# A change to a kernel

A Trainium2 kernel in raw Bass. Each change is traced through the code before it is run; then its result is given, and at the end why.

## The inputs

From the reference program:

~~~python
D_MODEL = 1024
BATCH = 1
SEQ = 512
DEPTH = 2
N_A_LAYERS = DEPTH // 2
N_B_LAYERS = DEPTH - N_A_LAYERS
CHUNK = 128
GMLP_WIDTH = 2 * D_MODEL
GMLP_GROUPS = 16
GMLP_GROUP_DIM = GMLP_WIDTH // GMLP_GROUPS
N_HEADS = 16
HEAD_DIM = D_MODEL // N_HEADS
Q_BLOCK = 128
FFN_HIDDEN = -(-8 * D_MODEL // (3 * 256)) * 256
EPS = 1e-6
DEPTH_2 = 1
D_PLE = 256
M_HEADS = 4
M_QK = 128
M_V = 256
M_WIDTH = M_HEADS * M_V
M_CHUNK = 64
CONV_W = 4
A_HEADS = 8
A_DH = 64
A_WIDTH = A_HEADS * A_DH
IDX_HEADS = 8
IDX_DH = 64
TOPK_MAX = 256
REL_BUCKETS = 32
REL_MAX_DIST = 128
D_MIX = M_WIDTH + A_WIDTH
PROJ_SIZES = [
    M_HEADS * M_QK,
    M_HEADS * M_QK,
    M_WIDTH,
    M_WIDTH,
    M_WIDTH,
    2 * M_HEADS,
    A_WIDTH,
    A_WIDTH,
    A_WIDTH,
    A_WIDTH,
    IDX_HEADS * IDX_DH,
    IDX_DH,
    IDX_HEADS,
]
PROJ_TOTAL = int(sum(PROJ_SIZES))
SPLIT_POINTS = [int(v) for v in np.cumsum(PROJ_SIZES)[:-1]]
_drawn_inputs = setup_inputs
def setup_inputs(seed=0):
    out = dict(first_inputs(seed))
    for name, value in second_inputs(seed + 1).items():
        if name != "x":
            out[name + "_2"] = value
    return out
def setup_inputs(seed=0):
    import zlib
    import numpy as np
    out = dict(_drawn_inputs(seed))
    spreads = {}
    factors = {'pre_mix_g': 2.991,
     'post_ffn_g': 2.735,
     'a_b_in': 8.0,
     'a_ln_g': 8.0,
     'a_ln_b': 48.082,
     'kv_ada_b': 7.92,
     'kv_norm_g': 3.852,
     'k_norm_g': 8.0,
     'b_q_norm_g': 6.575,
     'rel_bias_2': 3.218,
     'm_norm_2': 3.551}
    for name, (base, spread) in spreads.items():
        noise = np.random.default_rng([zlib.crc32(name.encode()), seed]).standard_normal(out[name].shape)
        drawn = base * np.exp(spread * noise) if base else spread * noise
        out[name] = __import__('jax').numpy.asarray(drawn.astype(out[name].dtype))
    for name, factor in factors.items():
        out[name] = (out[name] * factor).astype(out[name].dtype)
    return out
~~~

## The kernel

This version passes the check below. Parts that the changes do not touch are left out, as marked.

~~~python
from contextlib import ExitStack
import numpy as np
import concourse.bass as bass
from concourse import mybir
from concourse.alu_op_type import AluOpType as ALU
F32 = mybir.dt.float32
F32R = mybir.dt.float32r
ACT = mybir.ActivationFunctionType
ds = bass.ds
P = 128
T = 512
NB = T // P
# ... lines 13 to 19 left out
MH, MQK, MV = 4, 128, 256
# ... lines 21 to 29 left out
RING = 4
REL_BUCKETS, REL_MAX_DIST = 32, 128
# ... lines 32 to 34 left out
def distance_buckets():
# ... lines 36 to 38 left out
    scale = np.float32(np.log(REL_MAX_DIST / exact))
    large = exact + (np.log(ratio) / scale * np.float32(REL_BUCKETS - exact)).astype(np.int32)
    bucket = np.where(dist < exact, dist, np.minimum(large, REL_BUCKETS - 1))
    return (bucket[None, :] == np.arange(REL_BUCKETS)[:, None]).astype(np.float32)
class Stage:
    def __init__(self, name, iters, kchunks, reader, token_major=False, second=None):
# ... lines 45 to 50 left out
        self.groups = 2 * iters
STAGES = [
# ... lines 53 to 59 left out
    Stage("mo", 2, DC, "act"), Stage("mz", 2, DC, "act"), Stage("az", 1, DC, "act"),
    Stage("mix_out", 2, 12, "dve"), Stage("ple", 4, DC, "dve", second=DPLE // P),
]
def number_stages():
    unit = group = 0
    count = {"act": 0, "dve": 0}
    for s in STAGES:
        s.unit0, s.group0, s.read0 = unit, group, count[s.reader]
        unit += s.per_body * s.iters
        group += s.groups
        count[s.reader] += s.groups
        assert unit % RING == 0 and group % 2 == 0
    return {s.name: s for s in STAGES}
def build_program(nc, io):
    S = number_stages()
    ctx = ExitStack()
    with ctx:
# ... lines 77 to 80 left out
        def place(name, shape, dt=F32, at=None):
            size = int(np.prod(shape[1:])) * 4
            if at is None:
                at = cursor[0]
                cursor[0] += (size + 31) // 32 * 32
            return nc.alloc_sbuf_tensor_at(name, shape, dt, offset=at)
        K = 1024
        ring_at = cursor[0]
        raw = place("raw", [P, RING, KU, COLS])
        w_lo = place("w_lo", [P, RING, KU, COLS], F32R, at=ring_at)
        w_hi = place("w_hi", [P, RING, KU, COLS], F32R)
        xT = place("xT", [P, DC, T])
        h_at = cursor[0]
        hh = place("hh", [P, DC, T], F32R)
        hl = place("hl", [P, DC, T], F32R)
        y_h = place("y_h", [P, DC, T], at=h_at)
# ... lines 97 to 116 left out
        sq_sum = place("sq_sum", [P, T])
        rstd = place("rstd", [P, T])
# ... lines 119 to 131 left out
        ph = cursor[0]
# ... lines 133 to 137 left out
        y_lo = place("y_lo", [P, GC, T], F32R, at=h_at)
# ... lines 139 to 152 left out
        fx = {
# ... lines 154 to 156 left out
            "o": place("fox_o", [P, NB, D], at=h_at),
            "p": place("fox_p", [P, 2, 1280], at=h_at + 16 * K), "pT": place("fox_pT", [P, 1280], at=h_at + 26 * K),
        }
        gl_f = place("gl_f", [16, 5, T], at=ph + 83 * K)
        wf_raw = place("wf_raw", [P, DC, P], at=ph + 98 * K)
        wf_lo = place("wf_lo", [P, DC, P], F32R, at=ph + 98 * K)
        wf_hi = place("wf_hi", [P, DC, P], F32R, at=ph + 94 * K)
        og_hi = place("og_hi", [P, DC, T], F32R, at=ph)
        og_lo = place("og_lo", [P, DC, T], F32R, at=ph + 16 * K)
        y_fox = place("y_fox", [P, DC, T], at=ph + 32 * K)
        mq = place("mq", [P, MH, T], at=ph)
        mk = place("mk", [P, MH, T], at=ph + 8 * K)
        mv = place("mv", [P, NB, MH * MV], at=ph + 16 * K)
        ogate = place("ogate", [P, DC, T], at=ph + 34 * K)
        ixq = place("ixq", [P, 4, T], at=ph + 34 * K)
        ixk = place("ixk", [P, T], at=ph + 42 * K)
        aq = place("aq", [P, 4, T], at=ph + 50 * K)
        ak = place("ak", [P, 4, T], at=ph + 58 * K)
        av = place("av", [P, NB, AH * 64], at=ph + 66 * K)
        az = place("az", [P, 4, T], at=ph + 74 * K)
        dmask = place("dmask", [P, 1280], at=ph + 82 * K)
        score = place("score", [P, 1152], at=ph + 87 * K)
        p_in = place("p_in", [P, NB, DPLE], at=ph + 82 * K)
        XW = 264
        xw_raw = place("xw_raw", [P, DC, XW], at=ph)
        xw_lo = place("xw_lo", [P, DC, XW], F32R, at=ph)
        xw_hi = place("xw_hi", [P, DC, XW], F32R, at=ph + 87 * K)
# ... lines 184 to 190 stand in the diff
        dx = {
            "rb": place("dsa_rb", [P, 2, T], at=ph + 87 * K), "mb": place("dsa_mb", [P, 2, 1280], at=ph + 91 * K),
            "p": place("dsa_p", [P, 2, 1280], at=ph + 16 * K), "pT": place("dsa_pT", [P, 1280], at=ph + 26 * K),
            "qs": place("dsa_qs", [P, T], at=h_at), "ks": place("dsa_ks", [P, T], at=h_at + 2 * K),
            "o": place("dsa_o", [P, NB, AH * 64], at=h_at + 8 * K), "mask": dmask,
        }
        mix_hi = place("mix_hi", [P, 12, T], F32R, at=ph)
        mix_lo = place("mix_lo", [P, 12, T], F32R, at=ph + 50 * K)
        pt_hi = place("pt_hi", [P, 2, T], F32R, at=ph + 24 * K)
        pt_lo = place("pt_lo", [P, 2, T], F32R, at=ph + 28 * K)
        x_norm = place("x_norm", [P, DC, T], at=ph)
        x_out = place("x_out", [P, NB, D], at=ph + 16 * K)
        row_u = place("row_u", [AH, UROW], at=ph + 92 * K)
        one_hot = place("one_hot", [REL_BUCKETS, UROW], at=ph + 44 * K)
        acc = ctx.enter_context(nc.psum_tensor("acc", [P, 2, 2, T], F32))
        ms = ctx.enter_context(nc.psum_tensor("ms", [P, T], F32))
        ada_ps = ctx.enter_context(nc.psum_tensor("ada_ps", [P, T], F32))
        aux = ctx.enter_context(nc.psum_tensor("aux", [P, 2, T], F32))
        landed = [sem(f"w_landed{s}") for s in range(RING)]
        w_split_hi = sem("w_split_hi")
        w_split = sem("w_split")
        w_used = sem("w_used")
        acc_done = sem("acc_done")
        acc_read = {"act": sem("acc_read_act"), "dve": sem("acc_read_dve")}
        ada_landed = [sem("ada_landed0"), sem("ada_landed1")]
        par_in, x_landed, ws_in, b_in_in, q_bias_in, gates_in = (sem(n) for n in (
# ... lines 217 to 223 left out
        sq_added, ms_ready, std_ready, t_ready, h_hi, h_ready = (sem(n) for n in (
            "sq_added", "ms_ready", "std_ready", "t_ready", "h_hi", "h_ready"))
# ... lines 226 to 239 left out
        row_u_ready, dmask_ready, mz_ready, ogate_ready, fg_ready, em_ready = (sem(n) for n in (
            "row_u_ready", "dmask_ready", "mz_ready", "ogate_ready", "fg_ready", "em_ready"))
        mt_ps, mt_ready, m_staged, gb_ps, gb_ready, qk_ps = (sem(n) for n in (
            "mt_ps", "mt_ready", "m_staged", "gb_ps", "gb_ready", "qk_ps"))
        m_e_ready, m_s_ready, num_ps, r_ready, hm_sq, hm_ready = (sem(n) for n in (
            "m_e_ready", "m_s_ready", "num_ps", "r_ready", "hm_sq", "hm_ready"))
# ... lines 246 to 254 left out
        def times(eng, n, body, unroll=False):
# ... lines 256 to 261 left out
        def unit_no(st, i, j, x):
            return st.unit0 + i * st.per_body + (len(st.units[0]) if j else 0) + x
        def slot_of(st, i, j, x):
            n = unit_no(st, i if isinstance(i, int) else 0, j, x)
            return n % RING
        def load_unit(sp, st, src, i, j, x):
            n, s, (k0, nk) = unit_no(st, i, j, x), slot_of(st, i, j, x), st.units[j][x]
            sp.wait_ge(w_used, n + 1)
# ... lines 270 to 293 left out
        for name, c0 in (("ixq", O_IXQ), ("mqk", O_MQ), ("mv", O_MV), ("aqk", O_AQ), ("av", O_AV), ("mo", O_MO),
                         ("mz", O_MZ), ("az", O_AZ)):
            src_of[name] = columns(w2, c0, COLS)
        src_of["mix_out"] = columns(io["w_out_2"][0], 0, COLS)
# ... lines 298 to 304 left out
        for st in STAGES:
            st.landed0 = total
            total += 16 * st.dmas * st.per_body * st.iters // RING
        def landed_value(st, i, j, x):
            at = (len(st.units[0]) if j else 0) + x
            if isinstance(i, int):
                rounds = (i * st.per_body + at) // RING
            else:
                rounds = i * (st.per_body // RING) + at // RING
# ... lines 314 to 320 left out
        def load_group(sp, name, i, j):
            st = S[name]
            for x in range(len(st.units[j])):
                load_unit(sp, st, src_of[name], i, j, x)
        def load_stage(sp, name, ada=None, unroll=False, skip=0):
            st = S[name]
# ... lines 327 to 333 left out
            times(sp, st.iters, body, unroll or skip > 0 or st.per_body % RING != 0)
        CH = {"h0": 0, "y": 8, "h1": 24, "hkv": 32, "h2": 40, "og": 48, "h3": 56, "h4": 64, "mix": 72, "xg": 84, "pt": 92}
        def done(st, i, j):
            return unit_no(st, i, j, len(st.units[j]) - 1) + 1 + RING
# ... lines 338 to 357 left out
        def attention_pool(pool, a):
            pool.nop().then_inc(a["mb_ready"], 2)
# ... lines 360 to 370 left out
        def attention_act(act, a):
            act.nop().then_inc(a["pt_act"], 1)
# ... lines 373 to 376 left out
            def exps(h, e):
                act.wait_ge(a["sum_read"], h + 1)
                for b in range(NB):
                    act.wait_ge(a["lg_ready"], 4 * h + b + 9)
                    part = a["p"][:, e, OFF[b]:OFF[b] + WIDTH[b]]
                    act.activation(part, part, ACT.Exp, bias=negmax[:, e, b:b + 1], scale=-1.0,
# ... lines 383 to 409 left out
        def attention_pe(pe, a):
            pe.nop().then_inc(a["t_ps"], 6)
            pe.nop().then_inc(a["s_ps"], 1)
            pe.nop().then_inc(a["o_ps"], 1)
# ... lines 414 to 458 left out
        def attention_dve(dve, a, ending=None):
            dve.nop().then_inc(a["lg_ready"], 8)
            dve.nop().then_inc(a["pt_dve"], 2)
            dve.nop().then_inc(a["o_read"], 2)
            dve.nop().then_inc(a["sum_read"], 2)
# ... lines 464 to 499 left out
        def lead(eng, name, split, epilogue, following, unroll=False):
            st = S[name]
            def body(i):
                split(eng, st, i, 1)
                epilogue(st, i, 0)
                split(eng, st, i + 1, 0)
                epilogue(st, i, 1)
            times(eng, st.iters - 1, body, unroll or st.per_body % RING != 0)
            split(eng, st, st.iters - 1, 1)
            epilogue(st, st.iters - 1, 0)
            if following:
                split(eng, S[following], 0, 0)
            epilogue(st, st.iters - 1, 1)
        def split_hi(act, st, i, j):
# ... lines 514 to 523 left out
        def wait_sums(eng, st, i, j):
            eng.wait_ge(w_used, done(st, i, j))
# ... lines 526 to 530 left out
        def _(sp):
# ... lines 532 to 592 left out
            for name in ("mo", "mz", "az"):
                load_stage(sp, name)
            load_group(sp, "mix_out", 0, 0)
# ... lines 596 to 598 left out
            load_stage(sp, "mix_out", skip=1)
# ... lines 600 to 606 left out
        def _(act):
            act.nop().then_inc(acc_read["act"], 2)
# ... lines 609 to 616 left out
            def deviation(ev):
                act.wait_ge(ms_ready, ev + 1)
                act.activation(rstd[:], ms[:], ACT.Sqrt, bias=eps[:], scale=1.0 / D).then_inc(std_ready, 1)
            def hi_chunks(name, n, hi, t0=None):
                for k in range(n):
                    c = CH[name] + k
# ... lines 623 to 625 left out
            act.activation(c_act[:], par_b[:, 104:112], ACT.Silu).then_inc(c_ok, 1)
            squares_of_x(0, 0)
            deviation(0)
            split_hi(act, S["mlp_u"], 0, 0)
            hi_chunks("h0", DC, hh)
            def epi_u(st, i, j):
# ... lines 632 to 636 left out
                ins.then_inc(acc_read["act"], 1)
            lead(act, "mlp_u", split_hi, epi_u, "mlp_v")
# ... lines 639 to 642 left out
            lead(act, "mlp_v", split_hi, epi_v, "mlp_out")
# ... lines 644 to 646 left out
            def output_epilogue(ev, y):
                def epi(st, i, j):
# ... lines 649 to 651 left out
                    act.activation(y[:, 4 * i + 2 * j:4 * i + 2 * j + 2, :], sums(j), ACT.Copy).then_inc(acc_read["act"], 1)
                return epi
            lead(act, "mlp_out", split_hi, output_epilogue(1, y_mlp), "gu0", unroll=True)
# ... lines 655 to 657 left out
            hi_chunks("h1", DC, hh)
            def gu_epilogue(st, i, j):
                wait_sums(act, st, i, j)
                act.wait_ge(acc_read["dve"], st.read0 + 2 * i + j + 1)
                act.activation(tmp[:, j, :], sums(j)[:, 0, :], ACT.Silu).then_inc(sg_ready, 1)
            lead(act, "gu0", split_hi, gu_epilogue, "down0")
            lead(act, "down0", split_hi, output_epilogue(3, y_h), "k", unroll=True)
# ... lines 665 to 667 left out
            hi_chunks("hkv", DC, hh)
            def head_norm_epilogue(dst, c0):
                def epi(st, i, j):
# ... lines 671 to 677 left out
                    act.activation(dst[:, t:t + 2, :], sums(j), ACT.Copy).then_inc(acc_read["act"], 1)
# ... lines 679 to 683 left out
            def head_deviation(c):
                for m in range(2):
# ... lines 686 to 688 left out
                    act.activation(tmp[:, m, :], aux[:, m, :], ACT.Sqrt, bias=eps[:], scale=1.0 / DH).then_inc(hstd, 1)
            lead(act, "k", split_hi, head_norm_epilogue(k_fox, 0), "v", unroll=True)
            act.wait_ge(wf_in, 16)
            act.activation(wf_hi[:], wf_raw[:], ACT.Copy).then_inc(wf_split_hi, 1)
            def tokens_epilogue(dst):
                def epi(st, i, j):
                    wait_sums(act, st, i, j)
                    c = COLS * (2 * i + j)
                    act.activation(dst[:, :, c:c + COLS], sums_tok(j), ACT.Copy).then_inc(acc_read["act"], 1)
                return epi
            lead(act, "v", split_hi, tokens_epilogue(v_fox), "q", unroll=True)
            def log_sigmoid(parts, ab, n):
                act.wait_ge(ls_abs, n)
                act.activation(ab, ab, ACT.Exp, scale=-1.0)
                act.drain()
                act.activation(ab, ab, ACT.Ln, bias=1.0).then_inc(ls_log, 1)
            log_sigmoid(NH, gl_f[:, 1, :], 1)
            act.wait_ge(w_used, S["q"].unit0 + RING)
            hi_chunks("h2", DC, hh)
            lead(act, "q", split_hi, head_norm_epilogue(q_fox, 8), "gate", unroll=True)
            def func_epilogue(dst, func):
                def epi(st, i, j):
                    wait_sums(act, st, i, j)
                    t = 4 * i + 2 * j
                    act.activation(dst[:, t:t + 2, :], sums(j), func).then_inc(acc_read["act"], 1)
                return epi
            lead(act, "gate", split_hi, func_epilogue(gate, ACT.Sigmoid), "fox_out", unroll=True)
# ... lines 716 to 718 left out
            lead(act, "fox_out", split_hi, output_epilogue(5, y_fox), "gu1", unroll=True)
# ... lines 720 to 722 left out
            hi_chunks("h3", DC, hh)
            lead(act, "gu1", split_hi, gu_epilogue, "down1")
            lead(act, "down1", split_hi, output_epilogue(7, y_h), "ixq", unroll=True)
# ... lines 726 to 730 left out
            hi_chunks("h4", DC, hh)
            def scaled_epilogue(dst, scale):
                def epi(st, i, j):
                    wait_sums(act, st, i, j)
                    t = 4 * i + 2 * j
                    act.activation(dst[:, t:t + 2, :], sums(j), ACT.Copy, scale=scale).then_inc(acc_read["act"], 1)
                return epi
            lead(act, "ixq", split_hi, scaled_epilogue(ixq, 64.0 ** -0.5), "mqk", unroll=True)
            for n in range(3 * IH):
                w = WIDTH[1 + n // IH]
                act.wait_ge(ix_ps, n + 1)
                if n >= 4:
                    act.wait_ge(ix_added, n - 3)
                act.activation(tmp[:, n % 4, 0:w], aux[:, n % 2, 0:w], ACT.Relu).then_inc(ix_relu, 1)
            def conv_epilogue(st, i, j):
                wait_sums(act, st, i, j)
                t = 4 * i + 2 * j
                if t >= 2:
                    act.wait_ge(conv_ready, t)
                else:
                    act.wait_ge(xpad_zero, 1)
                act.activation(xpad[:, :, 3:3 + T], sums(j), ACT.Copy).then_inc(acc_read["act"], 1)
                act.drain().then_inc(xpad_ready, 1)
                for m in range(2):
                    dst = mq[:, t + m, :] if t + m < MH else mk[:, t + m - MH, :]
                    act.wait_ge(conv_ready, t + m + 1)
                    act.activation(dst, tmp[:, 2 + m, :], ACT.Silu).then_inc(conv_used, 1)
            lead(act, "mqk", split_hi, conv_epilogue, "mv", unroll=True)
            lead(act, "mv", split_hi, tokens_epilogue(mv), "aqk", unroll=True)
            def aqk_epilogue(st, i, j):
                wait_sums(act, st, i, j)
                t = 4 * i + 2 * j
                dst = aq[:, t:t + 2, :] if t < 4 else ak[:, t - 4:t - 2, :]
                act.activation(dst, sums(j), ACT.Copy, scale=64.0 ** -0.5 if t < 4 else 1.0).then_inc(acc_read["act"], 1)
            lead(act, "aqk", split_hi, aqk_epilogue, "av", unroll=True)
            lead(act, "av", split_hi, tokens_epilogue(av), "mo", unroll=True)
# ... lines 767 to 772 stand in the diff
                if t >= 2:
                    act.wait_ge(ogate_ready, t)
# ... lines 775 to 789 stand in the diff
                for s in range(NB):
                    bias = mt[:, 0, s, ds(h, 1)]
                    ins = act.activation(m_e[:, TOFF[s]:TOFF[s] + P], tmp[:, 1, s * P:(s + 1) * P], ACT.Exp, bias=bias)
                    if s < NB - 1:
                        ins = act.activation(m_e[:, TOFF[s] + P:TOFF[s] + TW[s]], tmp[:, 0, (s + 1) * P:T], ACT.Exp, bias=bias)
                ins.then_inc(m_e_ready, 1)
            def head_squares(h):
                act.wait_ge(r_ready, h + 1)
                for b in range(NB):
                    ins = act.activation(tmp[:, 2 + b // 2, (b % 2) * MV:(b % 2 + 1) * MV], aux[:, b // 2, (b % 2) * MV:(b % 2 + 1) * MV],
                                         ACT.Square, scale=m_stat[:, 1, ds(h, 1), b:b + 1].rearrange("p a b -> p (a b)"),
                                         accum_out=m_stat[:, 2, ds(h, 1), b:b + 1].rearrange("p a b -> p (a b)"))
                act.drain()
                act.nop().then_inc(hm_sq, 1)
            def mlstm_head(h):
                stage_head(h + 1)
                decays(h + 1)
# ... lines 807 to 813 stand in the diff
            act.activation(m_stat[:, 3], m_stat[:, 2], ACT.Sqrt, bias=eps[:], scale=1.0 / MV).then_inc(hm_std, 1)
            attention_act(act, dx)
            hi_chunks("mix", 12, mix_hi)
            def mix_epilogue(st, i, j):
                for m in range(2):
                    k = 4 * i + 2 * j + m
                    act.wait_ge(acc_read["dve"], st.read0 + 2 * i + j + 1 + 2)
                    act.activation(hh[:, k, :], xT[:, k, :], ACT.Copy).then_inc(h_hi, 1)
            lead(act, "mix_out", split_hi, mix_epilogue, "ple", unroll=True)
            hi_chunks("pt", 2, pt_hi, t0=84)
            def ple_epilogue(st, i, j):
                if j == 0:
                    wait_sums(act, st, i, j)
                    if i == 0:
                        act.wait_ge(h_ready, CH["pt"] + 2)
                    act.wait_ge(acc_read["dve"], st.read0 + 2 * i + 2)
                    act.activation(tmp[:, 0:2, :], sums(0), ACT.Sigmoid).then_inc(sg_ready, 1)
            lead(act, "ple", split_hi, ple_epilogue, None, unroll=True)
            squares_of_x(9, 40)
            deviation(9)
            for b in range(NB):
                act.wait_ge(ot_ps, b + 1)
                act.activation(x_out[:, b, :].rearrange("p (a n) -> p a n", a=2), acc[:, b % 2], ACT.Copy).then_inc(out_ready, 1)
        @block.gpsimd
        def _(pool):
            pool.memset(eps[:], EPS)
            pool.memset(ones[:], 1.0)
# ... lines 841 to 858 left out
            def zero_sum(ev):
                if ev:
                    pool.wait_ge(ms_ready, ev)
                pool.memset(sq_sum[:], 0.0)
                pool.drain()
            def add_square(ev, k):
                pool.wait_ge(sq_ready, 8 * ev + k + 1)
                pool.tensor_tensor(sq_sum[:], sq_sum[:], sq[:, k % 2, :], ALU.add)
# ... lines 867 to 871 left out
            def lo_chunks(name, n, hi, lo, src=None):
                for k in range(n):
                    c = CH[name] + k
                    pool.wait_ge(h_hi, c + 1)
                    x = tmp[:, c % 4, :] if src is None else src[:, k, :]
                    pool.tensor_tensor(lo[:, k, :], x, hi[:, k, :].bitcast(F32), ALU.subtract).then_inc(h_ready, 1)
# ... lines 878 to 883 left out
            split_lo(pool, S["mlp_u"], 0, 0)
            lo_chunks("h0", DC, hh, hl)
            lead(pool, "mlp_u", split_lo, nothing, "mlp_v")
            lead(pool, "mlp_v", split_lo, nothing, "mlp_out")
# ... lines 888 to 895 left out
            lead(pool, "mlp_out", split_lo, square_epilogue(1), "gu0", unroll=True)
            add_squares(2)
            lo_chunks("h1", DC, hh, hl)
            pool.nop().then_inc(act_ready, 2)
# ... lines 900 to 904 left out
            lead(pool, "gu0", split_lo, gu_epilogue, "down0")
            lead(pool, "down0", split_lo, square_epilogue(3), "k", unroll=True)
            add_squares(4)
            lo_chunks("hkv", DC, hh, hl)
# ... lines 909 to 914 left out
            lead(pool, "k", split_lo, nothing, "v", unroll=True)
            pool.wait_ge(wf_split_hi, 1)
            pool.tensor_tensor(wf_lo[:], wf_raw[:], wf_hi[:].bitcast(F32), ALU.subtract).then_inc(wf_split, 1)
            lead(pool, "v", split_lo, nothing, "q", unroll=True)
            lo_chunks("h2", DC, hh, hl)
            lead(pool, "q", split_lo, nothing, "gate", unroll=True)
            lead(pool, "gate", split_lo, nothing, "fox_out", unroll=True)
            attention_pool(pool, fx)
            lo_chunks("og", DC, og_hi, og_lo)
            lead(pool, "fox_out", split_lo, square_epilogue(5), "gu1", unroll=True)
            add_squares(6)
            lo_chunks("h3", DC, hh, hl)
            lead(pool, "gu1", split_lo, gu_epilogue, "down1")
            lead(pool, "down1", split_lo, square_epilogue(7), "ixq", unroll=True)
# ... lines 929 to 932 left out
            lo_chunks("h4", DC, hh, hl)
            for name, following in (("ixq", "mqk"), ("mqk", "mv"), ("mv", "aqk"), ("aqk", "av"), ("av", "mo"), ("mo", "mz")):
                lead(pool, name, split_lo, nothing, following, unroll=True)
# ... lines 936 to 940 left out
            lead(pool, "mz", split_lo, mz_epilogue, "az", unroll=True)
            lead(pool, "az", split_lo, nothing, "mix_out", unroll=True)
# ... lines 943 to 945 left out
            def mix_epilogue(st, i, j):
                for m in range(2):
                    k = 4 * i + 2 * j + m
                    pool.wait_ge(h_hi, CH["xg"] + k + 1)
                    pool.tensor_tensor(hl[:, k, :], xT[:, k, :], hh[:, k, :].bitcast(F32), ALU.subtract).then_inc(h_ready, 1)
            lead(pool, "mix_out", split_lo, mix_epilogue, "ple", unroll=True)
            lo_chunks("pt", 2, pt_hi, pt_lo)
            lead(pool, "ple", split_lo, nothing, None, unroll=True)
            add_squares(9)
        @block.tensor
        def _(pe):
            pe.nop().then_inc(w_used, RING)
# ... lines 958 to 961 left out
            def gemm(name, hi, lo, ready, ready0, after=None, unroll=False, second=None):
                st = S[name]
                before = STAGES[STAGES.index(st) - 1] if st.group0 else None
                def body(i):
                    for j in range(2):
                        pe.wait_ge(acc_read[st.reader], st.read0 + 2 * i + j + 1)
                        if before and before.reader != st.reader:
                            pe.wait_ge(acc_read[before.reader], before.read0 + before.groups + j + 1)
                        a_hi, a_lo, a_ready, a_ready0 = second if second and j else (hi, lo, ready, ready0)
                        kc = st.kchunks[j]
                        for x, (k0, nk) in enumerate(st.units[j]):
                            s = slot_of(st, i, j, x)
                            pe.wait_ge(w_split, unit_no(st, i, j, x) + 1)
                            pe.wait_ge(a_ready, a_ready0 + k0 + nk)
                            for kk in range(nk):
                                k = k0 + kk
                                if st.token_major:
                                    for b in range(NB):
                                        blk = slice(b * P, (b + 1) * P)
                                        wh, wl = w_hi[:, s, kk, :], w_lo[:, s, kk, :]
                                        ins = products(sums_tok(j)[:, b, :], ((a_hi[:, k, blk], wh), (a_hi[:, k, blk], wl), (a_lo[:, k, blk], wh)),
                                                       k == 0 and b % 2 == 0, k == kc - 1, True)
                                else:
                                    for m in range(2):
                                        col = slice(m * P, (m + 1) * P)
                                        wh, wl = w_hi[:, s, kk, col], w_lo[:, s, kk, col]
                                        ins = products(sums(j)[:, m, :], ((wh, a_hi[:, k, :]), (wh, a_lo[:, k, :]), (wl, a_hi[:, k, :])),
                                                       k == 0, k == kc - 1)
                            ins.then_inc(w_used, 1)
                        if after:
                            after(i, j)
                times(pe, st.iters, body, unroll or st.per_body % RING != 0)
# ... lines 994 to 1003 left out
            def mean_square(ev):
                pe.wait_ge(sq_added, 8 * ev + 8)
                pe.matmul(ms[:], ones[:], sq_sum[:], start=True, stop=True).then_inc(ms_ready, 1)
# ... lines 1007 to 1028 left out
            gemm("mlp_u", hh, hl, h_ready, CH["h0"], lambda i, j: ada_column(8 + 2 * i + j, j))
            gemm("mlp_v", hh, hl, h_ready, CH["h0"], lambda i, j: ada_column(16 + 2 * i + j, j))
# ... lines 1031 to 1047 left out
            gemm("mlp_out", y_hi, y_lo, h_ready, CH["y"], kv_columns, unroll=True)
            mean_square(1)
            mean_square(2)
            gemm("gu0", hh, hl, h_ready, CH["h1"], lambda i, j: ada_column(32 + 2 * i + j, j))
            gemm("down0", act_hi, act_lo, act_ready, 2, lambda i, j: ada_column(54 + j, j) if i == 0 else None, unroll=True)
# ... lines 1053 to 1063 left out
            gemm("k", hh, hl, h_ready, CH["hkv"], head_squares(0), unroll=True)
            pe.wait_ge(wf_split, 1)
            pe.wait_ge(hstd, 8)
            for k in range(DC):
                ins = products(aux[:, 0, :], ((wf_hi[:, k, :], hh[:, k, :]), (wf_hi[:, k, :], hl[:, k, :]), (wf_lo[:, k, :], hh[:, k, :])),
                               k == 0, k == DC - 1)
            ins.then_inc(f_ps, 1)
            gemm("v", hh, hl, h_ready, CH["hkv"], unroll=True)
            pe.wait_ge(f_read, 1)
            gemm("q", hh, hl, h_ready, CH["h2"], head_squares(8), unroll=True)
            gemm("gate", hh, hl, h_ready, CH["h2"], unroll=True)
            attention_pe(pe, fx)
            def to_features(src, n, done_sem, read_sem, c0, r0, scale=None):
                for k in range(n):
                    if c0 + k >= 2:
                        pe.wait_ge(read_sem, r0 + k - 1)
                    for b in range(NB):
                        dst, part = aux[:, k % 2, b * P:(b + 1) * P], src[:, b, k * P:(k + 1) * P]
                        if scale is None:
                            ins = pe.transpose(dst, part, ident[:])
                        else:
                            ins = pe.matmul(dst, part, scale(k, b), start=True, stop=True)
                    ins.then_inc(done_sem, 1)
            pe.wait_ge(fx["o_read"], NH + 2)
            to_features(fx["o"], DC, og_ps, t_ready, 0, CH["og"])
            gemm("fox_out", og_hi, og_lo, h_ready, CH["og"], unroll=True)
            mean_square(5)
            mean_square(6)
            gemm("gu1", hh, hl, h_ready, CH["h3"])
            gemm("down1", act_hi, act_lo, act_ready, FC + 2, unroll=True)
# ... lines 1094 to 1096 left out
            pe.wait_ge(h_ready, CH["h4"] + DC)
            for n in range(2):
                for k in range(DC):
                    wh, wl = xw_hi[:, k, n * P:(n + 1) * P], xw_lo[:, k, n * P:(n + 1) * P]
                    ins = products(aux[:, n, :], ((wh, hh[:, k, :]), (wh, hl[:, k, :]), (wl, hh[:, k, :])), k == 0, k == DC - 1)
            for b in range(NB):
                blk = slice(b * P, (b + 1) * P)
                for k in range(DC):
                    wh, wl = xw_hi[:, k, 256:264], xw_lo[:, k, 256:264]
                    ins = products(ms[:, b * IH:(b + 1) * IH], ((hh[:, k, blk], wh), (hh[:, k, blk], wl), (hl[:, k, blk], wh)),
                                   k == 0, k == DC - 1)
            ins.then_inc(xw_ps, 1)
            gemm("ixq", hh, hl, h_ready, CH["h4"], unroll=True)
            pe.wait_ge(xw_read, 1)
            pe.wait_ge(acc_read["act"], S["mqk"].read0 + 2)
            for n in range(3 * IH):
                b, h = 1 + n // IH, n % IH
                half = slice(64 * (h % 2), 64 * (h % 2) + 64)
                if n >= 2:
                    pe.wait_ge(ix_relu, n - 1)
                pe.matmul(aux[:, n % 2, 0:WIDTH[b]], ixq[half, h // 2, b * P:(b + 1) * P], ixk[half, 0:WIDTH[b]],
                          start=True, stop=True).then_inc(ix_ps, 1)
            gemm("mqk", hh, hl, h_ready, CH["h4"], unroll=True)
            pe.wait_ge(one_hot_in, 16)
            pe.wait_ge(gates_in, 64)
            pe.wait_ge(ix_relu, 3 * IH)
            pe.matmul(aux[0:AH, 0, :], rel[:], one_hot[:, 0:T], start=True, stop=True)
            pe.matmul(aux[0:AH, 1, 0:UROW - T], rel[:], one_hot[:, T:UROW], start=True, stop=True).then_inc(u_ps, 1)
            gemm("mv", hh, hl, h_ready, CH["h4"], unroll=True)
            gemm("aqk", hh, hl, h_ready, CH["h4"], unroll=True)
# ... lines 1127 to 1133 stand in the diff
                for b in range(NB):
                    c = (n * NB + b) * MH
# ... lines 1136 to 1146 stand in the diff
                                    start=True, stop=True)
                ins.then_inc(qk_ps, 1)
            def head_values(h, e):
                pe.wait_ge(m_s_ready, h + 2)
                pe.wait_ge(hm_ready, h + 1)
                pe.wait_ge(hm_sq, h + 1)
                for b in range(NB):
                    for s in range(b + 1):
                        w = m_s[:, e, TOFF[s] + (b - s) * P:TOFF[s] + (b - s + 1) * P]
# ... lines 1156 to 1170 stand in the diff
            pe.wait_ge(hm_ready, MH + 1)
            pe.wait_ge(hm_sq, MH + 1)
            attention_pe(pe, dx)
            pe.wait_ge(dx["o_read"], AH + 2)
            pe.wait_ge(m_diag_ready, 1)
            to_features(hm, 8, mix_t, t_ready, 0, CH["mix"], lambda k, b: m_diag[:, k * P // MV * NB + b, :])
            to_features(dx["o"], 4, mix_t, t_ready, 8, CH["mix"] + 8)
            gemm("mix_out", mix_hi, mix_lo, h_ready, CH["mix"])
            pe.wait_ge(p_landed, 16)
            for k in range(2):
                for b in range(NB):
                    ins = pe.transpose(aux[:, k, b * P:(b + 1) * P], p_in[:, b, k * P:(k + 1) * P], ident[:])
                ins.then_inc(p_t, 1)
            gemm("ple", hh, hl, h_ready, CH["xg"], second=(pt_hi, pt_lo, h_ready, CH["pt"]))
            mean_square(9)
            pe.wait_ge(xn_ready, DC)
            for b in range(NB):
                if b >= 2:
                    pe.wait_ge(out_ready, b - 1)
                for k in range(DC):
                    ins = pe.transpose(acc[:, b % 2, k // 4, (k % 4) * P:(k % 4 + 1) * P], x_norm[:, k, b * P:(b + 1) * P], ident[:])
                ins.then_inc(ot_ps, 1)
        @block.vector
        def _(dve):
            dve.nop().then_inc(acc_read["dve"], 2)
            dve.nop().then_inc(ada_used, 2)
            def ada_step(w_col, step, par, finish=True):
# ... lines 1198 to 1217 left out
            def inverse_deviation(ev):
                dve.wait_ge(std_ready, ev + 1)
                dve.reciprocal(rstd[:], rstd[:])
                dve.drain()
            def free_tmp(c):
                if c >= 4:
                    dve.wait_ge(h_ready, c - 3)
            def normed(name, gain, scale=None, shift=None):
                if scale is None:
                    col = gain
                else:
                    dve.scalar_tensor_tensor(scol[:], scale, 1.0, gain, ALU.add, ALU.mult)
                    col = scol[:]
                for k in range(0, DC, 2):
                    for m in range(2):
                        c = CH[name] + k + m
                        free_tmp(c)
                        dve.tensor_tensor(tmp[:, c % 4, :], xT[:, k + m, :], rstd[:], ALU.mult)
                    dve.drain()
                    for m in range(2):
                        c = CH[name] + k + m
# ... lines 1239 to 1241 left out
            def add_normed(y, gain, gate_col):
                dve.tensor_tensor(bcol[:], gate_col, gain, ALU.mult)
                for k in range(0, DC, 2):
                    for m in range(2):
                        dve.tensor_tensor(tmp[:, (k + m) % 4, :], y[:, k + m, :], rstd[:], ALU.mult)
# ... lines 1247 to 1272 left out
            times(dve, S["mlp_u"].iters, u_body)
            dve.wait_ge(b_in_in, 16)
            st = S["mlp_v"]
            def v_body(i):
                for j in range(2):
# ... lines 1278 to 1280 left out
                    dve.tensor_tensor(v[:, :, ds(c, COLS)], sums_tok(j), b_in[:, ds(c, COLS)].unsqueeze(1).broadcast_to([P, NB, COLS]),
                                      ALU.add).then_inc(acc_read["dve"], 1)
# ... lines 1283 to 1307 left out
            for g in range(16):
                c = CH["y"] + g
# ... lines 1310 to 1322 left out
            def feed_forward(name, l, ada=None):
                st = S[name]
                def body(i):
                    for j in range(2):
# ... lines 1327 to 1332 left out
                        dve.tensor_tensor(tmp[:, 2 + j, :], sums(j)[:, 1, :], tmp[:, j, :], ALU.mult).then_inc(acc_read["dve"], 1)
# ... lines 1334 to 1374 left out
            for k in range(DC):
                c = CH["og"] + k
# ... lines 1377 to 1387 left out
            normed("h4", par_b[:, 72:80])
# ... lines 1389 to 1422 left out
                dve.tensor_copy(work, part)
                dve.drain()
                def round8(i):
                    dve.max(best[:], work)
                    dve.drain()
                    dve.match_replace(work, best[:], work, TAKEN)
                    dve.drain()
                times(dve, TOPK // 8, round8)
                sel_part = dmask[:, OFF[b]:OFF[b] + WIDTH[b]]
                dve.tensor_tensor(sel_part, part, work, ALU.not_equal)
                dve.drain()
                dve.tensor_scalar(sel_part, sel_part, -NEG, NEG, ALU.mult, ALU.add)
                if b == 1:
                    dve.tensor_copy(dmask[:, 0:P], tri[:])
            dve.drain().then_inc(dmask_ready, 1)
            dve.nop().then_inc(ix_done, 1)
            dve.wait_ge(u_ps, 1)
            dve.tensor_copy(row_u[:, 0:T], aux[0:AH, 0, :])
            dve.tensor_copy(row_u[:, T:UROW], aux[0:AH, 1, 0:UROW - T])
            dve.drain().then_inc(row_u_ready, 1)
            dve.tensor_scalar(sq[0:MH, 0, :], sq[0:MH, 0, :], bgate[:, 0:1], None, ALU.add)
            dve.tensor_scalar(sq[0:MH, 1, :], sq[0:MH, 1, :], bgate[:, 1:2], None, ALU.add)
            dve.drain()
            log_forget(sq[0:MH, 1, :], sq_sum[0:MH, :], rstd[0:MH, :], sq[0:MH, 1, :], 2)
            dve.tensor_tensor(sq[0:MH, 0, :], sq[0:MH, 0, :], sq[0:MH, 1, :], ALU.subtract)
            dve.drain()
# ... lines 1449 to 1454 stand in the diff
            def head_decays(h):
                dve.wait_ge(gb_ps, h + 1)
                dve.wait_ge(m_e_ready, h + 1)
                dve.tensor_copy(tmp[:, 0, :], ms[:])
                dve.drain()
                dve.tensor_tensor(tmp[:, 1, :].rearrange("p (b t) -> p b t", b=NB), tmp[:, 0, :].rearrange("p (b t) -> p b t", b=NB),
                                  tri_t[:].unsqueeze(1).broadcast_to([P, NB, P]), ALU.add).then_inc(gb_ready, 1)
            def head_weights(h, e):
                dve.wait_ge(m_e_ready, h + 2)
                dve.wait_ge(qk_ps, h + 2)
                for s in range(NB):
                    ins = dve.tensor_tensor(m_s[:, e, TOFF[s]:TOFF[s] + TW[s]], bank(s)[:, 0:TW[s]], m_e[:, TOFF[s]:TOFF[s] + TW[s]], ALU.mult)
                ins.then_inc(m_s_ready, 1)
            def head_outputs(h):
                dve.wait_ge(num_ps, h + 2)
                den = m_stat[:, 0, ds(h, 1), :].rearrange("p a b -> p (a b)")
                dve.scalar_tensor_tensor(den, ada_ps[:, 0:NB], -1.0, mt[:, 1, :, ds(h, 1)].rearrange("p b a -> p (b a)"),
                                         ALU.mult, ALU.max)
                dve.drain()
                dve.tensor_tensor(den, den, ada_ps[:, 0:NB], ALU.max)
                dve.drain()
                dve.reciprocal(m_stat[:, 1, ds(h, 1), :].rearrange("p a b -> p (a b)"), den).then_inc(r_ready, 1)
# ... lines 1477 to 1483 stand in the diff
            head_decays(1)
            def mlstm_pair(i):
                head_weights(2 * i + 1, 1)
                head_outputs(2 * i)
                head_decays(2 * i + 2)
                head_weights(2 * i + 2, 0)
                head_outputs(2 * i + 1)
                head_decays(2 * i + 3)
            times(dve, MH // 2 - 1, mlstm_pair)
            head_weights(MH - 1, 1)
            head_outputs(MH - 2)
            head_outputs(MH - 1)
            def head_scales():
                dve.wait_ge(hm_std, 1)
                dve.reciprocal(m_stat[:, 4], m_stat[:, 3])
                dve.drain()
                dve.tensor_tensor(m_stat[:, 4], m_stat[:, 4], m_stat[:, 1], ALU.mult)
                dve.drain()
                dve.tensor_tensor(m_diag[:], ident[:].unsqueeze(1).broadcast_to([P, NB * MH, P]),
                                  m_stat[:, 4].rearrange("p h b -> p (h b)").unsqueeze(2).broadcast_to([P, NB * MH, P]), ALU.mult) \
                    .then_inc(m_diag_ready, 1)
            attention_dve(dve, dx, head_scales)
            for k in range(12):
                c = CH["mix"] + k
                free_tmp(c)
                dve.wait_ge(mix_t, k + 1)
# ... lines 1510 to 1512 left out
                else:
                    dve.tensor_tensor(tmp[:, c % 4, :], aux[:, k % 2, :], az[:, k - 8, :], ALU.mult).then_inc(t_ready, 1)
            st = S["mix_out"]
            for i in range(st.iters):
                for j in range(2):
                    wait_sums(dve, st, i, j)
                    t = 4 * i + 2 * j
                    dve.tensor_tensor(xT[:, t:t + 2, :], xT[:, t:t + 2, :], sums(j), ALU.add).then_inc(acc_read["dve"], 1)
            for k in range(2):
                dve.wait_ge(p_t, k + 1)
                c = CH["pt"] + k
                free_tmp(c)
                dve.tensor_copy(tmp[:, c % 4, :], aux[:, k, :]).then_inc(t_ready, 1)
            st = S["ple"]
            for i in range(st.iters):
                dve.wait_ge(sg_ready, 2 * FC + i + 1)
                dve.nop().then_inc(acc_read["dve"], 1)
                dve.drain()
                wait_sums(dve, st, i, 1)
                dve.tensor_tensor(tmp[:, 2:4, :], sums(1), tmp[:, 0:2, :], ALU.mult).then_inc(acc_read["dve"], 1)
# ... lines 1533 to 1536 left out
            for k in range(0, DC, 2):
                for m in range(2):
                    dve.tensor_tensor(x_norm[:, k + m, :], xT[:, k + m, :], rstd[:], ALU.mult)
# ... lines 1540 to 1562 left out
~~~

## The check

Each version is built for the chip and then run in the instruction-level simulator with its race detector on. The run must end, and the outputs must be finite and agree with the reference within bounds. A version can fail by a data race, a semaphore race, a deadlock, NaN or inf, wrong values, a read of memory that it has not written, or a refusal by the build. The simulator fills memory that was never written with NaN and refuses most reads of bytes that still belong to an earlier tile.

## Change 1, to the kernel above

~~~diff
--- before.py
+++ after.py
@@ -184,7 +184,7 @@
         xpad = place("xpad", [P, 2, 516], at=ph + 87 * K + 4608)
         m_diag = place("m_diag", [P, NB * MH, P], at=ph + 91 * K)
         mks = place("mks", [P, T], at=ph + 32 * K)
-        sel_h = place("sel_h", [MH, P], at=h_at)
+        sel_h = place("sel_h", [MH, P], at=ph + 101 * K)
         m_e = place("m_e", [P, 1280], at=h_at + K // 2)
         m_s = place("m_s", [P, 2, 1280], at=h_at + 5 * K + K // 2)
         hm = place("hm", [P, NB, MH * MV], at=h_at + 16 * K)
@@ -767,6 +767,9 @@
             act.wait_ge(ix_done, 1)
             act.wait_ge(row_u_ready, 1)
             lead(act, "mo", split_hi, func_epilogue(ogate, ACT.Sigmoid), "mz", unroll=True)
+            log_sigmoid(MH, sq_sum[0:MH, :], 2)
+            act.wait_ge(fg_ready, 1)
+            act.activation(rstd[0:MH, :], rstd[0:MH, :], ACT.Exp, scale=-1.0).then_inc(em_ready, 1)
             def mz_epilogue(st, i, j):
                 wait_sums(act, st, i, j)
                 t = 4 * i + 2 * j
@@ -775,15 +778,13 @@
                 act.activation(tmp[:, 2:4, :], sums(j), ACT.Silu).then_inc(acc_read["act"], 1)
                 act.drain().then_inc(mz_ready, 1)
             lead(act, "mz", split_hi, mz_epilogue, "az", unroll=True)
-            lead(act, "az", split_hi, func_epilogue(az, ACT.Silu), "mix_out", unroll=True)
-            log_sigmoid(MH, sq_sum[0:MH, :], 2)
-            act.wait_ge(fg_ready, 1)
-            act.activation(rstd[0:MH, :], rstd[0:MH, :], ACT.Exp, scale=-1.0).then_inc(em_ready, 1)
-            act.wait_ge(w_used, S["mix_out"].unit0 + RING)
             def stage_head(h):
                 act.wait_ge(qk_ps, h + 1)
                 act.activation(mks[:].unsqueeze(1), mk[:, ds(h, 1), :], ACT.Copy, scale=MQK ** -0.5).then_inc(m_staged, 1)
                 act.activation(sel_h[:].unsqueeze(1), sel[:, ds(h, 1), :], ACT.Copy).then_inc(m_staged, 1)
+            stage_head(0)
+            lead(act, "az", split_hi, func_epilogue(az, ACT.Silu), "mix_out", unroll=True)
+            act.wait_ge(w_used, S["mix_out"].unit0 + RING)
             def decays(h):
                 act.wait_ge(gb_ready, h + 2)
                 act.wait_ge(m_s_ready, h + 1)
@@ -807,7 +808,6 @@
                 head_squares(h)
             act.nop().then_inc(m_e_ready, 1)
             act.nop().then_inc(hm_sq, 1)
-            stage_head(0)
             decays(0)
             times(act, MH - 1, mlstm_head)
             head_squares(MH - 1)
@@ -1127,7 +1127,8 @@
             gemm("av", hh, hl, h_ready, CH["h4"], unroll=True)
             gemm("mo", hh, hl, h_ready, CH["h4"], unroll=True)
             gemm("mz", hh, hl, h_ready, CH["h4"], unroll=True)
-            gemm("az", hh, hl, h_ready, CH["h4"], unroll=True)
+            pe.nop().then_inc(qk_ps, 1)
+            pe.nop().then_inc(num_ps, 1)
             pe.wait_ge(em_ready, 1)
             pe.wait_ge(row_u_ready, 1)
             for n, src in enumerate((sq[0:MH, 0, :], rstd[0:MH, :])):
@@ -1136,11 +1137,14 @@
                     ins = pe.matmul(ada_ps[:, c:c + MH], src[:, b * P:(b + 1) * P], ident[0:MH, 0:MH], start=True, stop=True)
             ins.then_inc(mt_ps, 1)
             pe.wait_ge(mt_ready, 1)
-            pe.wait_ge(acc_read["act"], S["az"].read0 + S["az"].groups + 2)
-            def head_products(h):
+            def head_gates(h):
                 pe.wait_ge(m_staged, 2 * h + 2)
                 pe.wait_ge(gb_ready, h + 1)
                 pe.matmul(ms[:], sel_h[:], sq_sum[0:MH, :], start=True, stop=True).then_inc(gb_ps, 1)
+            head_gates(0)
+            gemm("az", hh, hl, h_ready, CH["h4"], unroll=True)
+            pe.wait_ge(acc_read["act"], S["az"].read0 + S["az"].groups + 2)
+            def head_products(h):
                 pe.wait_ge(m_s_ready, h + 1)
                 for s in range(NB):
                     ins = pe.matmul(bank(s)[:, 0:TW[s]], mks[:, s * P:(s + 1) * P], mq[:, ds(h, 1), s * P:T].rearrange("p a t -> p (a t)"),
@@ -1156,15 +1160,16 @@
                         pe.matmul(aux[:, b // 2, (b % 2) * MV:(b % 2 + 1) * MV], w, mv[:, s, ds(h * MV, MV)], start=s == 0, stop=s == b)
                         ins = pe.matmul(ada_ps[:, b:b + 1], w, ones[:, 0:1], start=s == 0, stop=s == b)
                 ins.then_inc(num_ps, 1)
-            pe.nop().then_inc(qk_ps, 1)
-            pe.nop().then_inc(num_ps, 1)
             head_products(0)
             def mlstm_pair(i):
+                head_gates(2 * i + 1)
                 head_products(2 * i + 1)
                 head_values(2 * i, 0)
+                head_gates(2 * i + 2)
                 head_products(2 * i + 2)
                 head_values(2 * i + 1, 1)
             times(pe, MH // 2 - 1, mlstm_pair)
+            head_gates(MH - 1)
             head_products(MH - 1)
             head_values(MH - 2, 0)
             head_values(MH - 1, 1)
@@ -1449,6 +1454,7 @@
             dve.tensor_tensor_scan(sq_sum[0:MH, :], sq[0:MH, 0, :], sq[0:MH, 0, :], 0.0, ALU.max, ALU.max)
             dve.drain()
             dve.tensor_tensor(rstd[0:MH, :], sq_sum[0:MH, :], sq[0:MH, 1, :], ALU.add).then_inc(fg_ready, 1)
+            dve.nop().then_inc(gb_ready, 1)
             dve.wait_ge(mt_ps, 1)
             dve.tensor_copy(mt[:].rearrange("p n b h -> p (n b h)"), ada_ps[:, 0:2 * NB * MH]).then_inc(mt_ready, 1)
             dve.drain()
@@ -1477,7 +1483,6 @@
                 dve.wait_ge(hm_sq, h + 2)
                 dve.tensor_copy(hm[:, :, ds(h * MV, MV)], aux[:].rearrange("p a (b d) -> p (a b) d", b=2)).then_inc(hm_ready, 1)
             dve.nop().then_inc(hm_ready, 1)
-            dve.nop().then_inc(gb_ready, 1)
             dve.nop().then_inc(m_s_ready, 1)
             head_decays(0)
             head_weights(0, 0)
~~~

### Trace

1. Hunks in order.
   - `sel_h` moves from `h_at` to `ph + 101 * K` ([4, 128] fp32, 512 B per partition).
   - ACT: `log_sigmoid(MH, ...)`, the `fg_ready` wait and the `em_ready` Exp move from after "az" to between "mo" and "mz".
   - ACT: `stage_head(0)` moves before the "az" lead; the `w_used` wait stays after "az".
   - PE: the `qk_ps` and `num_ps` nops, gate transposes into `ada_ps` and `mt_ready` wait now precede gemm "az". `head_gates` (bank `ms`) is split from `head_products`; `head_gates(0)` precedes "az".
   - PE: the head loop calls gates, then products.
   - DVE: the `gb_ready` nop moves to just after `fg_ready`.

2. Bytes of `sel_h`: ph+101K to 101.5K. `dsa_mb` is 2·1280·4 = 10 KiB from 91K and ends at exactly 101K. `m_diag` covers 91K to 99K, `xpad` ends near 95.6K, and `score` ends at 91.5K. `wf_raw`/`wf_lo` cover 98K to 102K, so the space already existed. Their last PE read is in the product before gemm "v", far behind ACT through later `w_used` waits. Placements in lines 133 to 152 are partly left out and cannot be checked.

3. Why the old address mattered: "az" still reads `hh` at `h_at`. Does an early write now reach `h_at`? `stage_head(0)` writes `mks` (ph+32K to 34K, between `mv`'s end and `ogate`'s start) and `sel_h`. `m_e` is written first in `decays(0)`, after `act.wait_ge(w_used, S["mix_out"].unit0 + RING)`, which is reached when "az" is finished. `m_s` on DVE needs `m_e_ready` 2, later still.

4. ACT's early log-sigmoid: it waits `ls_abs` 2. DVE reaches `log_forget` after `row_u_ready`, and no printed DVE line there waits on mz or az. DVE then runs the scan, `fg_ready`, ACT's Exp and `em_ready`. "mz" uses `tmp[:, 2:4]` and `ogate`, not `sq_sum` or `rstd`; Pool's next `sq_sum` work is event 9.

5. Can PE and ACT lock before "az"? PE finishes mz, and its nop gives `qk_ps` = 1. `em_ready` needs only ACT after mo and DVE. `mt_ps` lets DVE copy `ada_ps` and raise `mt_ready`. `head_gates(0)` needs `m_staged` 2 and `gb_ready` 1. ACT gives `m_staged` after the mz lead, whose split of az (0, 0) needs slots freed by mz, not by az. Its final epilogue needs mz sums and `ogate_ready`. `stage_head(0)` needs `qk_ps` 1, already given. No edge points back to gemm "az".

6. The `gb_ready` nop: a DVE nop does not wait for earlier engine work. The gate matmul reads `sq_sum`, written by the scan, and `dve.drain()` stands between scan and nop. The undrained `rstd` add is covered by `fg_ready` and `em_ready`. Older `ms` contents belong to the index weights, and PE had waited `xw_read` 1; the reading lines are left out.

7. `gb_ready` by hand: nop 1, `head_gates(0)` waits 1. `head_decays(0)` waits `gb_ps` 1 and makes it 2; ACT `decays(0)` waits 2 and `head_gates(1)` waits 2. For h = 3, gates wait 4, given by `head_decays(2)`; `head_decays(3)` makes 5 and `decays(3)` waits 5. The second increment follows PE's wait through `gb_ps`, so no different increment meets it.

8. `m_staged` and `qk_ps`: head 0 gives 2, head 1 gives 4 after `qk_ps` 2, and head 3 gives 8 after `qk_ps` 4. The `qk_ps` increment sits on the last product of head h−1, after its gate matmul; the Trainium skill's TensorE page says matmuls complete in program order, so `sel_h` and `mks` are free. `num_ps` starts at 1 and its first printed wait is for 2.

9. Does early `gb_ps` let DVE write `tmp[:, 0]` during az? `head_decays(0)` also waits `m_e_ready` 1, whose ACT nop remains after the az lead. Pool's mz input is `tmp[:, 2:4]`, and az's epilogue writes `az` directly.

10. PSUM: during az PE writes `acc`; DVE reads `ada_ps` after `mt_ps` and `ms` after `gb_ps`. These are separate tensors, 2 KiB each. `head_products(0)` overwrites product banks only after the retained `acc_read["act"]` wait.

11. New early reads: `mk` is complete after "mqk" on ACT itself, ordered by later epilogues. `sel`'s writer is left out; ACT's `row_u_ready` wait follows DVE's `u_ps` wait, which follows PE's `gates_in` 64.

12. No fault was found. The riskiest new access is the early `sel_h` write beside az; the move off `h_at` closes it, with `head_gates(0)` ordered by `m_staged`. Residual doubt is unseen placements near ph+101K and `sel`'s writer. The forecast is a pass.

Verdict before the run: it passes the check (chance of passing: 86 in 100).

### Result

The version passed the check.

## Why change 1 passed

A near version deadlocked:

~~~text
DeadlockException: Deadlock detected!
simulate(): machine quiescent with 19 timeline(s) still parked — deadlock:
  core 0 I-10249: parked on SemWait { wait: SyncWait { sync_type: semaphore, id: 192, ant_name: Some("m_staged"), wait_mode: sem_ge_imm, wait_value: Some(2), wait_reg: None }, receive_overhead_ns: 12 }
  core 0 I-13202: parked on SemWait { wait: SyncWait { sync_type: semaphore, id: 193, ant_name: Some("gb_ps"), wait_mode: sem_ge_imm, wait_value: Some(1), wait_reg: None }, receive_overhead_ns: 11 }
[cut]
~~~

From that version to this one:

~~~diff
--- before.py
+++ after.py
@@ -1128,4 +1128,6 @@
             gemm("mo", hh, hl, h_ready, CH["h4"], unroll=True)
             gemm("mz", hh, hl, h_ready, CH["h4"], unroll=True)
+            pe.nop().then_inc(qk_ps, 1)
+            pe.nop().then_inc(num_ps, 1)
             pe.wait_ge(em_ready, 1)
             pe.wait_ge(row_u_ready, 1)
@@ -1159,6 +1161,4 @@
                         ins = pe.matmul(ada_ps[:, b:b + 1], w, ones[:, 0:1], start=s == 0, stop=s == b)
                 ins.then_inc(num_ps, 1)
-            pe.nop().then_inc(qk_ps, 1)
-            pe.nop().then_inc(num_ps, 1)
             head_products(0)
             def mlstm_pair(i):
~~~

The place that could most easily have broken is the start of the head pipeline on PE. `head_gates(0)` now stands in front of gemm "az" and opens with `pe.wait_ge(m_staged, 2 * h + 2)`, a wait for 2. Only ACT's `stage_head(0)` raises `m_staged`, and its first line is `act.wait_ge(qk_ps, h + 1)`, a wait for 1. No `head_products` has run by then, so that 1 can come only from `pe.nop().then_inc(qk_ps, 1)`.

The passing version puts this nop right after gemm "mz", ahead of `head_gates(0)` in PE's program order. ACT therefore stages head 0, PE's gate matmul raises `gb_ps`, and gemm "az" follows.

In the near version the nops stood just before `head_products(0)`, behind `head_gates(0)` on the same queue. PE waited for `m_staged`, ACT for `qk_ps`, and PE could not reach the nop. The message shows waits on `m_staged` for 2 and on `gb_ps` for 1; these are likely PE's `head_gates(0)` and DVE's `head_decays(0)`. ACT's parked wait is not in the printed part.

The deciding rule comes from the code: the priming increment must precede, on its own queue, any wait that depends on it.

The trace in hindsight. The forecast was right. Step 5 decided it: it followed `qk_ps` 1 from the PE nop to `stage_head(0)`, then `m_staged` 2, and found no edge back to gemm "az". That is the cycle which the near version closed. Checked against the code, step 10 has one false number: `ada_ps` and `ms` are 2 KiB per partition each, but `acc`, [P, 2, 2, T] in fp32, is 8 KiB. The tensors are separate all the same, so its conclusion stands. The counts of steps 2, 7 and 8 hold: `dsa_mb` ends at ph+101K, `decays(3)` waits for `gb_ready` 5, and head 3 brings `m_staged` to 8. Steps 2, 6 and 11 touched left-out lines: the other placements near ph+101K, the reads of `ms` for the index weights, and the writer of `sel`. The pass settles these doubts for the simulator; a chip was not run.

To carry over. When a wait is moved earlier on one engine's queue, check that each priming nop which its producer on another engine needs also stands ahead of it on that queue.
